# A change to a kernel

A Trainium2 kernel in Tile. Each change is traced through the code before it is run; then its result is given, and at the end why.

## The inputs

From the reference program:

~~~python
D_MODEL = 1024
BATCH = 1
SEQ = 1024
DEPTH = 1
N_META = 16
HGRN_HEAD_V = 128
HGRN_WIDTH = D_MODEL // 2
HGRN_HEADS = HGRN_WIDTH // HGRN_HEAD_V
HGRN_EXPAND = 128
HGRN_KDIM = HGRN_HEADS * HGRN_EXPAND
CHUNK = 64
POOL_WINDOWS = (2, 4, 8, 16)
POOL_GROUPS = len(POOL_WINDOWS)
POOL_WIDTH = D_MODEL // 2
POOL_GROUP_DIM = POOL_WIDTH // POOL_GROUPS
D_FF = 2816
CONV_WIDTH = 3
EPS = 1e-6
LOG_FLOOR = 1e-30
SPLITS = (HGRN_KDIM, HGRN_KDIM, HGRN_WIDTH, HGRN_WIDTH, POOL_WIDTH, D_MODEL, D_MODEL)
IN_COLS = sum(SPLITS)
kernel_name = "hybrid_hgrn2_pool_convffn_trunk"
_drawn_inputs = setup_inputs
def setup_inputs(seed: int = 0) -> dict:
    key = jax.random.key(seed)
    ks = jax.random.split(key, 24)
    nrm = lambda k, shape, s: jax.random.normal(k, shape, jnp.float32) * s
    gain = lambda k, shape: 1.0 + nrm(k, shape, 0.05)
    return {
        "x": nrm(ks[0], (BATCH, SEQ, D_MODEL), 1.0),
        "meta_tokens": nrm(ks[1], (N_META, D_MODEL), 1.0),
        "mix_norm_pre": gain(ks[2], (DEPTH, D_MODEL)),
        "mix_norm_post": gain(ks[3], (DEPTH, D_MODEL)),
        "w_in": nrm(ks[4], (DEPTH, D_MODEL, IN_COLS), D_MODEL ** -0.5),
        "hgrn_lower_bounds": nrm(ks[5], (DEPTH, HGRN_KDIM), 0.5),
        "hgrn_out_norm": gain(ks[6], (DEPTH, HGRN_WIDTH)),
        "w_branch_hgrn": nrm(ks[7], (DEPTH, HGRN_WIDTH, D_MODEL), HGRN_WIDTH ** -0.5),
        "pool_proj": nrm(ks[8], (DEPTH, POOL_GROUPS, POOL_GROUP_DIM, POOL_GROUP_DIM), POOL_GROUP_DIM ** -0.5),
        "pool_scale": gain(ks[9], (DEPTH, POOL_WIDTH)),
        "w_branch_pool": nrm(ks[10], (DEPTH, POOL_WIDTH, D_MODEL), POOL_WIDTH ** -0.5),
        "w_out": nrm(ks[11], (DEPTH, D_MODEL, D_MODEL), D_MODEL ** -0.5),
        "ffn_norm_pre": gain(ks[12], (DEPTH, D_MODEL)),
        "ffn_norm_post": gain(ks[13], (DEPTH, D_MODEL)),
        "ffn_w_gate": nrm(ks[14], (DEPTH, D_MODEL, D_FF), D_MODEL ** -0.5),
        "ffn_w_up": nrm(ks[15], (DEPTH, D_MODEL, D_FF), D_MODEL ** -0.5),
        "ffn_conv_w": nrm(ks[16], (DEPTH, CONV_WIDTH, D_FF), CONV_WIDTH ** -0.5),
        "ffn_conv_b": nrm(ks[17], (DEPTH, D_FF), 0.02),
        "ffn_w_down": nrm(ks[18], (DEPTH, D_FF, D_MODEL), D_FF ** -0.5),
    }
def setup_inputs(seed=0):
    import zlib
    import numpy as np
    out = dict(_drawn_inputs(seed))
    spreads = {}
    factors = {'ffn_conv_b': 4.908}
    for name, (base, spread) in spreads.items():
        noise = np.random.default_rng([zlib.crc32(name.encode()), seed]).standard_normal(out[name].shape)
        drawn = base * np.exp(spread * noise) if base else spread * noise
        out[name] = __import__('jax').numpy.asarray(drawn.astype(out[name].dtype))
    for name, factor in factors.items():
        out[name] = (out[name] * factor).astype(out[name].dtype)
    return out
~~~

## The kernel

This version passes the check below. Parts that the changes do not touch are left out, as marked.

~~~python
from contextlib import ExitStack
import concourse.bass as bass
import concourse.tile as tile
from concourse import mybir
from concourse.masks import make_identity
from concourse._compat import with_exitstack
F32 = mybir.dt.float32
F32R = mybir.dt.float32r
U8 = mybir.dt.uint8
AF = mybir.ActivationFunctionType
ALU = mybir.AluOpType
P = 128
D = 1024
SEQ = 1024
NM = 16
L = SEQ + NM
KD = D // P
HALO = 2
T0 = NM - HALO
TQ = L - T0
CW = TQ // 3
HEADS = 4
B = 32
NCH = 8
FF = 2816
KF = FF // P
POOL_WINDOWS = (2, 4, 8, 16)
EPS = 1e-6
LOG_FLOOR = 1e-30
LSPLIT = 2.0 ** -60
LUP = 2.0 ** 60
KT = 6
HT = 514
EARLY = 4
EARLY_G = 2
SUMS_AT = {5: (2,), 6: (2, 1), 8: (3,), 9: (1, 3), 10: (1, 4), 11: (4, 0), 12: (0, 0)}
FM_SLOTS = 24
NRAW = 3
ZA = 4
AHEAD = 3
ORDER = ("F0 c0 Q0 h0 F1 h0 c1 Q1 h0 h1 F2 h1 c2 h0 Q2 h1 h2 G2 h0 h1 h2 h0 F3 h0 h2 c3 PV0 h1 h2 h1 Q3 h3 h1 "
         "h3 h1 PV1 h3 sp0 PV2 h2 h3 sa1 sp1 sp2 PP0 h2 PV3 h2 h3 sp3 PP1 h0 G3 h3 PP2 h3 PP3 BB0 h2 BB1 BB2 "
         "sa2 BB3 h3 BB4 BB5 sa0 sa3 BA0 BA1 BB6 BA2 BB7 BA3 BA4 BA5 BA6 BA7")
POOLED = ("e1k.0 e1k.3 kdmul.2 kdmul.3 kdsub.2 lk32.1 lk4.1 lk64.0 lq16.1 lq16.3 lq32.0 lq32.1 lq32.2 lq4.0 "
          "lq64.0 lq64.3 lq8.0 lq8.1 lq8.2 osg.2 qsmul.2 qsmul.3 sub2.2 sub32.1 sub4.1 sub8.1 sub8.3 wBA2 wBA6 "
          "wBA7 wBB2 wF0 wF2 wF3 wPP2 wPV0 wPV1 wPV2 wPV3 wQ0 wQ1 wQ3").split()
TRUNC = False
CH_ALL = [(0, 348), (348, 346), (694, 346)]
CH_Q = [(0, CW), (CW, CW), (2 * CW, CW)]
@with_exitstack
def trunk_kernel(ctx: ExitStack, tc: tile.TileContext, x, meta_tokens, mix_norm_pre,
                 mix_norm_post, w_in, hgrn_lower_bounds, hgrn_out_norm, w_branch_hgrn,
                 pool_proj, pool_scale, w_branch_pool, w_out, ffn_norm_pre, ffn_norm_post,
                 ffn_w_gate, ffn_w_up, ffn_conv_w, ffn_conv_b, ffn_w_down, out):
    nc = tc.nc
    act, dve, pool_e, pe = nc.scalar, nc.vector, nc.gpsimd, nc.tensor
    cnt = [0]
    const = ctx.enter_context(tc.tile_pool(name="const", bufs=1))
    upool = ctx.enter_context(tc.tile_pool(name="upool", bufs=2))
    wst = ctx.enter_context(tc.tile_pool(name="wst", bufs=3))
    sm = ctx.enter_context(tc.tile_pool(name="sm", bufs=4))
    PSUM = bass.MemoryType.PSUM
    stage = {}
    def open_pool(key, bufs, space=bass.MemoryType.SB):
        stage[key] = ExitStack()
        cnt[0] += 1
        stage[key, "p"] = stage[key].enter_context(
            tc.tile_pool(name=f"{key}{cnt[0]}", bufs=bufs, space=space, reuse_waits="tile"))
    def close_pool(*keys):
        for key in keys:
            stage[key].close()
    dram = ctx.enter_context(tc.tile_pool(name="dram", bufs=1, space=bass.MemoryType.DRAM))
    def nm(s):
        cnt[0] += 1
        return f"{s}_{cnt[0]}"
    def slot(n, dtype=F32, name="s"):
        return stage["fm", "p"].tile([P, n], dtype, tag="fm", name=nm(name), padded_shape=[P, L])
    def ubig(dtype, name, n=KD * L):
        return upool.tile([P, n], dtype, tag="u", name=nm(name), padded_shape=[P, KD * L])
    def bank(name="ps"):
        return stage["ps", "p"].tile([P, 512], F32, tag="ps", name=nm(name))
    def pair(name):
        return stage["pf", "p"].tile([P, 1024], F32, tag="pf", name=nm(name))
    def pair_banks(name="pt"):
        t = pair(name)
        return t[:, :512], t[:, 512:]
    def wraw_tile():
        return wst.tile([P, 1024], F32, tag="wraw", name=nm("wraw"), bufs=NRAW)
    def small(shape, name, tag, bufs=4):
        return sm.tile(shape, F32, tag=tag, name=nm(name), bufs=bufs)
    def rr(a):
        return a.bitcast(F32)
    open_pool("fm", FM_SLOTS)
    open_pool("ps", 8, PSUM)
    eps_t = const.tile([P, 1], F32, name="eps_t")
    dve.memset(eps_t, EPS)
    act.activation(small([P, 1], "std", "ns"), eps_t, AF.Sqrt)
    ident = const.tile([P, P], F32, name="ident")
    make_identity(nc, ident)
    onesm = const.tile([P, P], F32, name="onesm")
    pool_e.memset(onesm, 1.0 / P)
    def gain_bc(src, name):
        t = slot(D, name=name)
        nc.sync.dma_start(t, src[0].partition_broadcast(P))
        return t
    def wsplit(src, n_k, n_c, eng=dve):
        raw = wst.tile([P, n_k * n_c], F32, tag="wraw", name=nm("wraw"), bufs=NRAW, padded_shape=[P, 1024])
        nc.sync.dma_start(raw.rearrange("p (k c) -> p k c", k=n_k), src)
        hi = wst.tile([P, n_k * n_c], F32R, tag="whi", name=nm("whi"), padded_shape=[P, 1024])
        lo = wst.tile([P, n_k * n_c], F32R, tag="wlo", name=nm("wlo"), padded_shape=[P, 1024])
        act.copy(hi, raw)
        eng.tensor_tensor(lo, raw, rr(hi), ALU.subtract)
        return (hi.rearrange("p (k c) -> p k c", k=n_k), lo.rearrange("p (k c) -> p k c", k=n_k))
    class Loader:
        def __init__(self, srcs, get=wsplit):
            self.srcs, self.get, self.got, self.at = srcs, get, [], 0
            self.ahead()
        def ahead(self):
            while len(self.got) < min(len(self.srcs), self.at + AHEAD):
                self.got.append(self.get(*self.srcs[len(self.got)]))
        def next(self):
            self.at += 1
            return self.got[self.at - 1]
    def wblock(w, k0, n_k, c0, n_c):
        return w[k0 * P : (k0 + n_k) * P, c0 : c0 + n_c].rearrange("(k p) c -> p k c", p=P)
    def mm3(ps, a, b, first, last):
        (ahi, alo), (bhi, blo) = a, b
        pe.matmul(ps, ahi, bhi, start=first, stop=False)
        pe.matmul(ps, ahi, blo, start=False, stop=False)
        pe.matmul(ps, alo, bhi, start=False, stop=last)
    def proj(w, col, n_k, xs, chunks, ws=None, name="pj"):
        if ws is None:
            ws = wsplit(wblock(w, 0, n_k, col, P), n_k, P)
        whi, wlo = ws
        banks = [bank(name) for _ in chunks]
        for k in range(n_k):
            for (lo, n), ps in zip(chunks, banks):
                xhi, xlo = xs(k, lo, n)
                pe.matmul(ps[:, :n], whi[:, k, :], xhi, start=(k == 0), stop=False)
                pe.matmul(ps[:, :n], whi[:, k, :], xlo, start=False, stop=False)
            for (lo, n), ps in zip(chunks, banks):
                xhi, _ = xs(k, lo, n)
                pe.matmul(ps[:, :n], wlo[:, k, :], xhi, start=False, stop=(k == n_k - 1))
        return banks
    class Strassen:
        ORDER = ("P1", "P2", "P6", "P5", "P3", "P7", "P4")
        MOVING = dict(P1="b11", P2="b21", P3="b22", P4="t4", P5="t1", P6="t2", P7="t3")
        def __init__(self, units, run, early, quarters, span, put, whole):
            self.units, self.run, self.early, self.bq = units, run, early, quarters
            self.span, self.put, self.whole = span, put, whole
            self.raws, self.sums, self.p1s, self.halves = {}, {}, {}, {}
            self.seq = []
            for e in range(0, early, 2):
                self.seq += [(e, "P1"), (e + 1, "P1"), (e, "P2"), (e + 1, "P2")]
            for u in run:
                self.seq += [(u, p) for p in self.ORDER if u >= early or p not in ("P1", "P2")]
            self.got, self.at, self.prompt = [], 0, []
        def ahead(self, n):
            while len(self.got) < min(len(self.seq), self.at + n):
                i = len(self.got)
                if i % 2 == 0:
                    self.hi = wst.tile([P, 1024], F32R, tag="whi", name=nm("whi"))
                    self.lo = wst.tile([P, 1024], F32R, tag="wlo", name=nm("wlo"))
                hi, lo = (t[:, (i % 2) * 512 : (i % 2) * 512 + 512].rearrange("p (k c) -> p k c", k=4)
                          for t in (self.hi, self.lo))
                src = self.operand(*self.seq[i])
                act.copy(hi, src)
                (pool_e if 4 <= i < 2 * self.early else dve).tensor_tensor(lo, src, rr(hi), ALU.subtract)
                self.got.append((hi, lo))
        def load_first(self, u):
            w, c = self.units[u]
            t = wraw_tile()
            nc.sync.dma_start(t.rearrange("p (k c) -> p k c", k=KD), wblock(w, 0, KD, c, P))
            v = t.rearrange("p (k c) -> p k c", k=KD)
            self.raws[u, "first"] = (v[:, :4], v[:, 4:])
        def load_unit(self, u):
            if (u, "raw") in self.raws:
                return
            w, c = self.units[u]
            ab = []
            for h in range(2):
                t = wraw_tile()
                v = t.rearrange("p (k c) -> p k c", k=4)
                self.loaded = nc.sync.dma_start(v, wblock(w, 4 * h, 4, c, 2 * P))
                ab.append(v)
            a11, a21, a12, a22 = ab[0][:, :, :P], ab[0][:, :, P:], ab[1][:, :, :P], ab[1][:, :, P:]
            self.raws[u, "raw"] = (a11, a12, a22)
            sa, sb = slot(1024, name="swa"), slot(1024, name="swb")
            s1, s2, s3, s4 = (t[:, i * 512 : (i + 1) * 512].rearrange("p (k c) -> p k c", k=4)
                              for t in (sa, sb) for i in range(2))
            pool_e.tensor_tensor(s1, a21, a22, ALU.add)
            pool_e.tensor_tensor(s2, s1, a11, ALU.subtract)
            pool_e.tensor_tensor(s3, a11, a21, ALU.subtract)
            pool_e.tensor_tensor(s4, a12, s2, ALU.subtract)
            self.sums[u] = (s1, s2, s3, s4)
        def operand(self, u, p):
            if (u, "first") in self.raws and p in ("P1", "P2"):
                return self.raws[u, "first"][p == "P2"]
            if p in ("P1", "P2", "P4"):
                return self.raws[u, "raw"][("P1", "P2", "P4").index(p)]
            return self.sums[u][("P5", "P6", "P7", "P3").index(p)]
        def product(self, u, p, then=None):
            assert self.seq[self.at] == (u, p)
            x = pair(p)
            self.at += 1
            whi, wlo = self.got[self.at - 1]
            q = self.MOVING[p]
            c0, o0, n = self.span(u)
            cuts = [(c0, o0, 512 - o0), (c0 + 512 - o0, 512, n - 512 + o0)][: 1 + (n + o0 > 512)]
            for k in range(4):
                xh, xl = (self.bq[q + h][k * len(self.bq[q + h]) // 4] for h in "hl")
                kk = k % xh.shape[1]
                xh, xl = xh[:, kk, :], xl[:, kk, :]
                for c, o, w in cuts:
                    pe.matmul(x[:, o : o + w], whi[:, k, :], xh[:, c : c + w], start=(k == 0), stop=False)
                    pe.matmul(x[:, o : o + w], whi[:, k, :], xl[:, c : c + w], start=False, stop=False)
                for c, o, w in cuts:
                    pe.matmul(x[:, o : o + w], wlo[:, k, :], xh[:, c : c + w], start=False, stop=(k == 3))
            x = x[:, o0 : o0 + n]
            if then and self.prompt:
                then(x)
                self.ahead(self.prompt.pop(0) - self.at)
                return x
            self.ahead(4)
            if then:
                then(x)
            return x
        def half(self, key, i, n, name):
            if key not in self.halves:
                self.halves[key] = slot(2 * HT, name=name)
            return self.halves[key][:, i * HT : i * HT + n]
        def begin(self):
            self.load_first(0)
            self.load_first(1)
            self.ahead(4)
            self.load_first(2)
            self.load_first(3)
        def first(self, u):
            n = self.span(u)[2]
            key = (("e", u // 2), u % 2) if u < self.early else (("u", u), 0)
            self.p1s[u] = self.half(*key, n, "p1")
            return (lambda: self.product(u, "P1", lambda x: act.copy(self.p1s[u], x)),
                    lambda: self.product(u, "P2", lambda x: self.put(u, 0, 0, self.p1s[u], x)))
        def start_pair(self, e):
            p = [self.first(e + i) for i in range(2)]
            if e + 2 >= self.early:
                self.load_unit(self.run[0])
            return p
        def rest(self, u):
            u2 = self.p1s[u]
            dve.tensor_tensor(u2, u2, self.product(u, "P6"), ALU.add)
            x5 = self.product(u, "P5")
            self.put(u, 0, 1, u2, x5, self.product(u, "P3"))
            self.whole(u, 0)
            dve.tensor_tensor(u2, u2, self.product(u, "P7"), ALU.add)
            self.put(u, 1, 1, u2, x5)
            self.put(u, 1, 0, u2, self.product(u, "P4"))
            self.whole(u, 1)
        def finish(self):
            for i, u in enumerate(self.run):
                if i + 1 < len(self.run):
                    self.load_unit(self.run[i + 1])
                if u >= self.early:
                    for f in self.first(u):
                        f()
                self.rest(u)
    def halves_tmp(n):
        t = slot(8 * n, name=nm("tt"))
        return [t[:, i * 4 * n : (i + 1) * 4 * n].rearrange("p (k t) -> p k t", k=4) for i in range(2)]
    def parts(q, d, bq):
        n = 4 // len(bq[q])
        return [(slice(i * n, (i + 1) * n), t[:, :, d]) for i, t in enumerate(bq[q])]
    def put(q, src, d, eng, bq=None):
        for (ks, hi), (_, lo) in zip(parts(q + "h", d, bq or fq), parts(q + "l", d, bq or fq)):
            act.copy(hi, src[:, ks])
            eng.tensor_tensor(lo, src[:, ks], rr(hi), ALU.subtract)
    def row_rstd(ssq, rows, tag):
        std = small([P, 1], "std", tag + "s")
        act.activation(std[:rows], ssq[:rows], AF.Sqrt, bias=eps_t[:rows], scale=1.0 / D)
        rstd = small([P, 1], "rstd", tag + "r")
        dve.reciprocal(rstd[:rows], std[:rows])
        return rstd
    def norm_steps(row, rows, gbc):
        ssq = small([P, 1], "ssq", "nq")
        un = slot(D, name="un")
        act.activation(un[:rows], row[:rows], AF.Square, accum_out=ssq[:rows])
        rstd = row_rstd(ssq, rows, "n")
        yield un
        for j in range(2):
            n = slice(j * 512, (j + 1) * 512)
            dve.scalar_tensor_tensor(un[:rows, n], row[:rows, n], rstd[:rows], gbc[:rows, n], ALU.mult, ALU.mult)
            yield un
    def norm_rows(row, rows, gbc):
        return list(norm_steps(row, rows, gbc))[-1]
    def feature_steps(un, rows, uhi, ulo, t_at, more=None):
        for j in range(2):
            pt = bank("pt")
# ... lines 298 to 308 left out
    def to_features(*args):
        for _ in feature_steps(*args):
            pass
# ... lines 312 to 314 left out
    WIN = w_in[0]
    CQ, CF, CI, CG, CV, CA, CB = 0, 512, 1024, 1536, 2048, 2560, 3584
    row_tiles = [(0, NM)] + [(NM + P * i, P) for i in range(NCH)]
    def load_row(t0, rows):
        row = slot(D, name="row")
        src = meta_tokens[:, :] if t0 == 0 else x[0, t0 - NM : t0 - NM + rows, :]
        nc.sync.dma_start(row[:rows], src)
        return row
    def load_wi(j):
        raw = slot(1024, name="wiraw")
        nc.sync.dma_start(raw.rearrange("p (k c) -> p k c", k=2), wblock(WIN, 2 * j, 2, CI, 512))
        return raw
# ... lines 327 to 333 left out
    NPR = 4 * KF + 3 * HEADS
    for at, n, src in ((0, 3 * KF, ffn_conv_w[0].rearrange("j (f p) -> (j f) p", p=P)),
                       (3 * KF, KF, ffn_conv_b[0].rearrange("(f p) -> f p", p=P)),
                       (4 * KF, HEADS, hgrn_lower_bounds[0].rearrange("(h p) -> h p", p=P)),
                       (4 * KF + HEADS, HEADS, hgrn_out_norm[0].rearrange("(h p) -> h p", p=P)),
                       (4 * KF + 2 * HEADS, HEADS, pool_scale[0].rearrange("(h p) -> h p", p=P))):
        nc.sync.dma_start(prow[at : at + n], src)
    par = const.tile([P, NPR], F32, name="par")
    cvw = par[:, : 3 * KF].rearrange("p (j f) -> p j f", j=3)
    cvb = par[:, 3 * KF : 4 * KF]
    lbt, ong, psc = (par[:, 4 * KF + i * HEADS : 4 * KF + (i + 1) * HEADS] for i in range(3))
    lb = const.tile([P, HEADS], F32, name="lb")
    oml = const.tile([P, HEADS], F32, name="oml")
    def params():
        pt = bank("pp")
        pe.transpose(pt[:, :NPR], prow[:NPR], ident[:NPR, :NPR])
        dve.tensor_copy(par, pt[:, :NPR])
        gam = const.tile([P, HEADS], F32, name="gam")
        gsum = const.tile([P, HEADS], F32, name="gsum")
        dve.tensor_tensor(gam, lbt, lbt, ALU.subtract)
        act.activation(gam, gam, AF.Exp)
        dve.reciprocal(gsum, gam)
        dve.tensor_tensor(gam, gam, gsum, ALU.mult)
        dve.tensor_tensor(lb, gam, gam, ALU.subtract)
        dve.tensor_scalar(lb, lb, 0.0, 1.0, ALU.max, ALU.min)
        dve.tensor_scalar(oml, lb, -1.0, 1.0, ALU.mult, ALU.add)
    again = const.tile([P, L], U8, name="again")
    pool_e.memset(again, 1)
    pool_e.memset(again[:, 0:1], 0)
    pool_e.memset(again[:, NM:].rearrange("p (c t) -> p c t", c=NCH)[:, :, 0:1], 0)
    ones1 = slot(P, name="ones1")
    dve.memset(ones1[:1], 1.0)
    g1 = slot(D, name="g1")
    junk_bank = bank("pj")
    def warm(n):
        for _ in range(n):
            pe.matmul(junk_bank[:, :P], onesm, ident, start=True, stop=True)
    warm(2)
    gps = [bank("pg1") for _ in range(2)]
    for j in range(2):
        pe.matmul(gps[j], ones1[:1], g1row[:1, j * 512 : (j + 1) * 512], start=True, stop=True)
    wi = []
    def split_wi(raw):
        if len(wi) < 3:
            hi, lo = (wst.tile([P, 1024], F32R, tag=t, name=nm(t)) for t in ("whi", "wlo"))
        else:
            hi, lo = slot(1024, F32R, "wihi"), slot(1024, F32R, "wilo")
        act.copy(hi, raw)
        dve.tensor_tensor(lo, raw, rr(hi), ALU.subtract)
        wi.append((hi, lo))
    def v_mm(ps, t0, k):
        hi, lo = wi[k // 2]
        c = slice((k % 2) * 512, (k % 2) * 512 + 512)
        mm3(ps[:, :], (uhi[:, k, t0 : t0 + P], ulo[:, k, t0 : t0 + P]), (hi[:, c], lo[:, c]), k == 0, k == KD - 1)
    def v_out(ps, t0):
        if t0 == 0:
            act.copy(vmeta[:NM], ps[:NM, :])
        else:
            v = slot(512, name="v")
            act.copy(v, ps)
            nc.sync.dma_start(vd[(t0 - NM) // P], v)
    uns = {}
    def v_norm(i):
        if i < len(vtiles):
            uns[i] = norm_rows(rows_in[i], vtiles[i][1], g1)
    t12 = {}
    def sums_of(t0):
        a = slice(t0 - 512, t0 - 512 + P)
        t1, t2 = t12[a.start] = halves_tmp(P)
        def more(j, src):
            if j == 0:
                dve.tensor_tensor(t1, src, rr(uhi[:, :4, a]), ALU.subtract)
                dve.tensor_tensor(t1, t1, rr(ulo[:, :4, a]), ALU.subtract)
            else:
                dve.tensor_tensor(t2, src, t1, ALU.subtract)
        return more
    def v_feat(i):
        if i < len(vtiles):
            t0, rows = vtiles[i]
            to_features(uns[i], rows, uhi, ulo, t0, sums_of(t0) if t0 >= NM + 5 * P else None)
    vd = dram.tile([NCH, P, 512], F32, name="vscr")
    vmeta = const.tile([P, 512], F32, name="vmeta")
    LEVELS = (2, 4, 8, 16)
    masks = {}
    mbase = const.tile([P, B], U8, name="mbase")
    mtmps = slot(P + len(LEVELS) * P // 2, name="mtmps")
    mtmp = mtmps[:, :P]
    def own_blocks(dst, src, n):
        for i in range(P // B):
            r = slice(i * B, (i + 1) * B)
            pool_e.tensor_copy(dst[r], src[r, i * n : (i + 1) * n])
    pool_e.memset(mtmp, 1.0)
    pool_e.affine_select(out=mtmp, in_=mtmp, compare_op=ALU.is_ge, fill=0.0, base=0,
                         pattern=[[-2, P // 2], [0, 2]], channel_multiplier=1)
    pool_e.affine_select(out=mtmp, in_=mtmp, compare_op=ALU.is_ge, fill=0.0, base=0,
                         pattern=[[2, P // 2], [1, 2]], channel_multiplier=-1)
    own_blocks(mbase, mtmp, B)
    for i, h in enumerate(LEVELS):
        mt = mtmps[:, P + i * P // 2 : P + (i + 1) * P // 2]
        pool_e.memset(mt, 1.0)
        pool_e.affine_select(out=mt, in_=mt, compare_op=ALU.is_ge, fill=0.0, base=0,
                             pattern=[[-2 * h, P // (2 * h)], [0, h]], channel_multiplier=1)
        pool_e.affine_select(out=mt, in_=mt, compare_op=ALU.is_ge, fill=0.0, base=h - 1,
                             pattern=[[2 * h, P // (2 * h)], [0, h]], channel_multiplier=-1)
        masks[h] = const.tile([P, B // 2], U8, name=f"mask{h}")
        own_blocks(masks[h], mt, B // 2)
    def V(c, h):
        return heads[h]["v"][:, c * P : (c + 1) * P]
    def u_all(k, lo, n):
        return uhi[:, k, lo : lo + n], ulo[:, k, lo : lo + n]
    def u_q(k, lo, n):
        return uhi[:, k, T0 + lo : T0 + lo + n], ulo[:, k, T0 + lo : T0 + lo + n]
    def blocks(t, lo, h):
        return t[:, lo:L].rearrange("p (b two h) -> p b two h", two=2, h=h)
    heads = [dict() for _ in range(HEADS)]
    def eng(op):
        return pool_e if op in POOLED else dve
    sgs = {}
    def post_f(h, pf):
        kk, b, f, f2 = slot(L, name="kk"), slot(L, name="b"), slot(L, name="f"), slot(L, name="f2")
        for (lo, n), ps in zip(CH_ALL, pf):
            act.activation(f[:, lo : lo + n], ps[:, :n], AF.Sigmoid)
            act.activation(kk[:, lo : lo + n], ps[:, :n], AF.Sigmoid, scale=-1.0)
        return lambda: chain_f(h, kk, b, f, f2)
    def chain_f(h, kk, b, f, f2):
        dve.tensor_scalar(f, f, oml[:, h : h + 1], lb[:, h : h + 1], ALU.mult, ALU.add)
        dve.tensor_scalar(f2, f, LOG_FLOOR, LSPLIT, ALU.max, ALU.min)
        dve.tensor_scalar(f, f, LSPLIT, None, ALU.max)
        act.activation(f2, f2, AF.Ln, scale=LUP)
        act.activation(f, f, AF.Ln)
        eng(f"lf.{h}").tensor_tensor(f, f, f2, ALU.add)
        dve.tensor_tensor_scan(b, again, f, 0.0, ALU.mult, ALU.add)
        heads[h].update(kk=kk, b=b, f=f)
    def post_q(h, pq):
        q = slot(L, name="q")
        for (lo, n), ps in zip(CH_ALL, pq):
            act.activation(q[:, lo : lo + n], ps[:, :n], AF.Copy, scale=oml[:, h : h + 1])
        heads[h]["q"] = q
    def head_steps(h):
        q, kk, b, lf = (heads[h][z] for z in ("q", "kk", "b", "f"))
        heads[h]["v"] = slot(NCH * P, name="vh")
        nc.sync.dma_start(heads[h]["v"].rearrange("p (c v) -> p c v", c=NCH),
                          vd[:, :, h * P : (h + 1) * P].rearrange("c p v -> p c v"))
        sc = slot(NCH * P, name="sc")
        scm = small([NM, NM], "scm", "scm", 2)
        pool_e.memset(sc, 0.0)
        near = small([P, NCH * B], "near", "near", 2)
        pool_e.memset(near, 0.0)
        pool_e.memset(scm, 0.0)
        def level_in(lv):
            lo = 0 if 2 * lv <= NM else NM
            nb = (L - lo) // (2 * lv)
            d = slot(L, name="d")
# ... lines 487 to 495 left out
        def level_mm(lv, qk):
            ps = bank("sl")
            half = lv >= B
            for c in range(NCH):
                t = NM + c * P
                if half:
                    for i in range(P // (2 * lv)):
                        s, n = t + 2 * lv * i, 2 * lv * i
# ... lines 504 to 506 left out
                for i in range(P // B):
                    own = qk[:, t + i * B : t + (i + 1) * B]
                    rhs = own.rearrange("p (b two h) -> p b two h", two=2, h=lv)[:, :, 1, :]
                    pe.matmul(ps[i * B : (i + 1) * B, c * B // 2 : (c + 1) * B // 2], own, rhs, start=True, stop=True)
            pm = None
            if 2 * lv <= NM:
                pm = bank("sm")
# ... lines 514 to 516 left out
        def level_out(lv, ps, pm):
            if lv >= B:
                o3 = sc.rearrange("p (c t) -> p c t", c=NCH)
                p3 = ps[:, : NCH * lv].rearrange("p (c h) -> p c h", c=NCH)
                for i in range(P // (2 * lv)):
                    n = 2 * lv * i
                    dve.tensor_copy(o3[n : n + lv, :, n + lv : n + 2 * lv], p3[n : n + lv])
                return
            n = B // 2
            dve.copy_predicated(near.rearrange("p (c b two h) -> p c b two h", c=NCH, two=2, h=lv)[:, :, :, 1, :],
                                masks[lv].rearrange("p (o b h) -> p o b h", o=1, h=lv).to_broadcast([P, NCH, n // lv, lv]),
                                ps[:, : NCH * n].rearrange("p (c b h) -> p c b h", c=NCH, h=lv))
            if pm is not None:
                dve.copy_predicated(scm.rearrange("p (b two h) -> p b two h", two=2, h=lv)[:, :, 1, :],
                                    masks[lv][:NM, : NM // 2].rearrange("p (b h) -> p b h", h=lv),
# ... lines 532 to 540 left out
        act.activation(qs, b, AF.Exp)
        for t0, n, w in ((0, 1, NM), (NM, NCH, P)):
            bc = b[:, t0 : t0 + n * w].rearrange("p (c t) -> p c t", t=w)
            kc = kd[:, t0 : t0 + n * w].rearrange("p (c t) -> p c t", t=w)
            eng(f"kdsub.{h}").tensor_tensor(kc, bc[:, :, w - 1 : w].to_broadcast([P, n, w]), bc, ALU.subtract)
        act.activation(kd, kd, AF.Exp)
        ebl = small([P, NCH], "ebl", "ebl", 2)
        act.activation(ebl.rearrange("p (c t) -> p c t", t=1),
                       b[:, NM:L].rearrange("p (c t) -> p c t", t=P)[:, :, P - 1 : P], AF.Exp)
# ... lines 550 to 628 left out
    sgd = dram.tile([EARLY_G, P, TQ], F32, name="gscr")
    def post_g(h, pg):
        sg = slot(TQ, name="sg")
        for (lo, n), ps in zip(CH_Q, pg):
            act.activation(sg[:, lo : lo + n], ps[:, :n], AF.Sigmoid)
        if h < EARLY_G:
            nc.sync.dma_start(sgd[h], sg)
        else:
            sgs[h] = sg
# ... lines 638 to 646 left out
        bufs = [s1, s2]
# ... lines 648 to 654 left out
    def pool_split(g):
        w = POOL_WINDOWS[g]
        cur, vp = pooled[g]
        if w > T0 + 1:
            c1 = small([P, 1], "c1", "c1", 2)
            dve.tensor_reduce(c1, vp[:, 0 : T0 + 1], mybir.AxisListType.X, ALU.add)
            dve.tensor_scalar(cur[:, T0 : T0 + 1], c1, float(w) / (T0 + 1), None, ALU.mult)
        dve.scalar_tensor_tensor(cur[:, T0:L], cur[:, T0:L], 1.0 / w, vp[:, T0:L], ALU.mult, ALU.subtract)
        pin[g] = split(cur[:, T0:L], "pl")
    def split(src, name):
        hi, lo_ = slot(TQ, F32R, name + "h"), slot(TQ, F32R, name + "l")
        act.copy(hi, src)
        dve.tensor_tensor(lo_, src, rr(hi), ALU.subtract)
        return hi, lo_
    def post_pp(g, pp):
        a, b_ = slot(TQ, F32R, "phi"), slot(TQ, F32R, "plo")
        for (lo, n), ps in zip(CH_Q, pp):
            act.activation(a[:, lo : lo + n], ps[:, :n], AF.Copy, scale=psc[:, g : g + 1])
            dve.scalar_tensor_tensor(b_[:, lo : lo + n], ps[:, :n], psc[:, g : g + 1], rr(a[:, lo : lo + n]),
                                     ALU.mult, ALU.subtract)
        phi[g], plo[g] = a, b_
    sas, sbs, z = {}, {}, {}
    sd = dram.tile([2 * KD, P, TQ], F32, name="sscr")
    def put_gate(u, i, h, a, b, c=None):
        g = slot(HT, name="sg")
        dve.tensor_tensor(g, a, b, ALU.add)
        if c is not None:
            dve.tensor_tensor(g, g, c, ALU.add)
        act.activation(g, g, AF.Sigmoid)
        if h == 0:
            nc.sync.dma_start(sd[2 * u + i, :, :HT], g)
        else:
            nc.sync.dma_start(sd[2 * u + i, :, HT:], g[:, HALO:])
    def load_gate(d, b, m):
        d[m] = slot(TQ, name="sa")
        nc.sync.dma_start(d[m], sd[b * KD + m])
    def post_branch(d, m, qa):
        for (lo, n), ps in zip(CH_Q, qa):
            dve.tensor_tensor(d[m][:, lo : lo + n], d[m][:, lo : lo + n], ps[:, :n], ALU.mult)
    ahl = {}
    def a_x(k, lo, n):
        return ahl[k][0][:, lo : lo + n], ahl[k][1][:, lo : lo + n]
    def p_x(k, lo, n):
        return phi[k][:, lo : lo + n], plo[k][:, lo : lo + n]
# ... lines 699 to 721 left out
    def two_halves(q):
        for h in "hl":
            gq[q + h] = [slot(2 * HT, F32R, q + h).rearrange("p (k t) -> p k t", k=2) for _ in range(2)]
# ... lines 725 to 752 left out
    E = mybir.EngineType
# ... lines 754 to 838 left out
    def split_z(c, k):
        zc = slot(2 * CW, F32R, "zc")
        zh, zl = zc[:, :CW], zc[:, CW:]
        act.copy(zh, z[k][:, c * CW : (c + 1) * CW])
        dve.tensor_tensor(zl, z[k][:, c * CW : (c + 1) * CW], rr(zh), ALU.subtract)
        return zh, zl
    z0 = []
    gens, after = {}, {}
# ... lines 847 to 869 left out
        after[kind, i] = post(banks)
# ... lines 871 to 876 left out
    hs = dram.tile([TQ, D], F32, name="hscr")
    close_pool("ps")
    open_pool("pf", 4, PSUM)
    Q = 4 * HT
    v1, v2 = ubig(F32R, "v1", 4 * Q), ubig(F32R, "v2", 4 * Q)
    fq = {}
# ... lines 883 to 885 left out
    def add_quarters(*names):
        for q in names:
            for h in "hl":
                fq[q + h] = [slot(2 * HT, F32R, q + h).rearrange("p (k t) -> p k t", k=2) for _ in range(2)]
    g2 = gain_bc(mix_norm_post, "g2")
    g3 = gain_bc(ffn_norm_pre, "g3")
    RT = CW // 3
    wlos = [dram.tile([P, D], F32, name=f"wlos{k}") for k in range(KD)]
    def wo_parts(c, k):
        if c == 0:
            hi, lo = wsplit(wblock(w_out[0], k, 1, 0, D), 1, D, pool_e)
            pool_e.dma_start(wlos[k], rr(lo[:, 0]))
            return hi, lo
        raw = wraw_tile()
        nc.sync.dma_start(raw, w_out[0][k * P : (k + 1) * P])
        hi, lo = (wst.tile([P, D], F32R, tag=t, name=nm(t)) for t in ("whi", "wlo"))
        nc.sync.dma_start(rr(lo), wlos[k])
        act.copy(hi, raw)
        return [t.rearrange("p (k c) -> p k c", k=1) for t in (hi, lo)]
    wo = Loader([(c, k) for c in range(3) for k in range(KD)], wo_parts)
    def by_rows(move):
        for r in (slice(0, RT - HALO), slice(RT - HALO, RT)):
            move(r)
    def load_res(t0):
        row = slot(D, name="row2")
        if t0 == 0:
            nc.sync.dma_start(row[:HALO], meta_tokens[T0:NM, :])
            nc.sync.dma_start(row[HALO:RT], x[0, 0 : RT - HALO, :])
        else:
            by_rows(lambda r: nc.sync.dma_start(row[r], x[0, t0 - HALO + r.start : t0 - HALO + r.stop, :]))
        return row
    def t_tmp(n, name):
        return slot(n, name=nm(name))
    def to_quarters(un, t_at, banks):
# ... lines 920 to 925 left out
        if n1:
            for src, q in zip(srcs, ("b11", "b21")):
                put(q, src[:, :, :n1], slice(t_at, t_at + n1), dve)
        f = max(0, HT - HALO - t_at)
        n2 = RT - f
# ... lines 931 to 939 left out
        dve.tensor_tensor(t2, c22, t1, ALU.subtract)
        put("t2", t2, d, dve)
        dve.tensor_tensor(c12, c22, c12, ALU.subtract)
        put("t1", t1, d, dve)
        put("b22", c22, d, pool_e)
        put("t3", c12, d, dve)
        negdiff(t2, t2, "b21", d)
        return lambda: put("t4", t2, d, pool_e)
    def combine(eng, dst, src, op, q, d):
        for h in "hl":
            for ks, t in parts(q + h, d, fq):
                eng.tensor_tensor(dst[:, ks], src[:, ks], rr(t), op)
            src = dst
    def negdiff(dst, src, q, d):
        pool_e.tensor_tensor(dst, rr(fq[q + "h"][0][:, :, d]), src, ALU.subtract)
        pool_e.tensor_tensor(dst, rr(fq[q + "l"][0][:, :, d]), dst, ALU.add)
    rows, z_at = {}, {}
    def next_z(n):
        for i in range(len(z_at), min(len(z_at) + n, 3 * KD)):
            z_at[i] = split_z(i // KD, i % KD)
    def mix_tile(c, k, w, x_, i):
        (whi, wlo), (zh, zl) = w, z_at[c * KD + k]
        t = slice(i * RT, (i + 1) * RT)
        for j in range(2):
            n = slice(j * 512, (j + 1) * 512)
            mm3(x_[:RT, n], (zh[:, t], zl[:, t]), (whi[:, 0, n], wlo[:, 0, n]), k == 0, k == KD - 1)
    class Rows:
        def __init__(self, c, tiles_):
            self.t0 = [c * CW + i * RT for i in range(3)]
            self.x, self.m, self.un, self.ssq = tiles_, [], [], []
        def take(self, i):
            m1, ssq = slot(D, name="m1"), small([P, 1], "ssq2", "mq", 6)
            junk = t_tmp(D, "junk")
            act.activation(junk[:RT], self.x[i][:RT], AF.Square, accum_out=ssq[:RT])
            dve.tensor_tensor(m1[:RT], self.x[i][:RT], g2[:RT], ALU.mult)
            self.m.append(m1)
            self.ssq.append(ssq)
        def add(self, i):
            m1, t0 = self.m[i], self.t0[i]
            rstd = row_rstd(self.ssq[i], RT, "m")
            dve.scalar_tensor_tensor(m1[:RT], m1[:RT], rstd[:RT], rows.pop(t0)[:RT], ALU.mult, ALU.add)
            by_rows(lambda r: nc.sync.dma_start(hs[t0 + r.start : t0 + r.stop, :], m1[r]))
        def norm(self, i):
            m1, ssq, un = self.m[i], small([P, 1], "ssq", "nq"), slot(D, name="un")
            act.activation(un[:RT], m1[:RT], AF.Square, accum_out=ssq[:RT])
            rstd = row_rstd(ssq, RT, "n")
            dve.scalar_tensor_tensor(un[:RT], m1[:RT], rstd[:RT], g3[:RT], ALU.mult, ALU.mult)
            self.un.append(un)
        def feat(self, i):
            return to_quarters(self.un[i], self.t0[i], pair_banks()) or (lambda: None)
    def load_rows(c):
        rows.update({c * CW + i * RT: load_res(c * CW + i * RT) for i in range(3)})
    WD = ffn_w_down[0]
    KH = KF // 2
    ysum = [dram.tile([P, 7, 512], F32, name=f"ysum{k}") for k in range(KH)]
    wsum = [dram.tile([P, 4, 512], F32, name=f"wsum{k}") for k in range(KH)]
    def store_y(m):
        y, k = ya_[m], m % KH
        s3 = slot(512, name="ys")
        pool_e.tensor_tensor(s3, y[:, 0], y[:, 1], ALU.add)
        if m < KH:
            nc.sync.dma_start(ysum[k][:, 0:2], y)
            nc.sync.dma_start(ysum[k][:, 3:6], s3.rearrange("p (o t) -> p o t", o=1).to_broadcast([P, 3, 512]))
        else:
            nc.sync.dma_start(ysum[k][:, 6], y[:, 0])
            nc.sync.dma_start(ysum[k][:, 2], y[:, 1])
            pool_e.dma_start(ysum[k][:, 1:4:2], y[:, 1:2].to_broadcast([P, 2, 512]), accum_op=ALU.add)
            pool_e.dma_start(ysum[k][:, 5], s3, accum_op=ALU.add)
    def sum_w(k):
        up_, dn = (WD[(KH * j + k) * P : (KH * j + k + 1) * P].rearrange("p (j c) -> p j c", j=2) for j in range(2))
        with tc.issue_after(ffn.loaded.ins):
            nc.sync.dma_start(wsum[k][:, 0:2], up_)
            nc.sync.dma_start(wsum[k][:, 2:4], dn)
        for n, (d, src) in enumerate(((0, up_[:, 1]), (1, dn[:, 1]), (3, wsum[k][:, 0]), (2, wsum[k][:, 3]))):
            later.append((tick[0] + (1, 1, 2, 3)[n], wsum[k][:, d], src))
    later, tick = [], [0]
    def add_later(all_=False):
        tick[0] += 1
        for e in [e for e in later if all_ or e[0] <= tick[0]]:
            later.remove(e)
            pool_e.dma_start(e[1], e[2], accum_op=ALU.add)
    UNITS = ([(j, 0) for j in range(EARLY)] + [(j, 1) for j in range(EARLY)]
             + [(j, up) for j in range(EARLY, KF // 2) for up in range(2)])
    RUN = [u for e in range(EARLY) for u in (e, e + EARLY)] + list(range(2 * EARLY, len(UNITS)))
    def span(up):
        return (2, 0, HT - 2) if up else (0, 254, HT)
    gs, ya_ = {}, {}
    def gate_tile(m):
        if m not in gs:
            gs[m] = slot(2 * HT, name="g").rearrange("p (h t) -> p h t", h=2)
        return gs[m]
    def conv(m):
        if m not in ya_:
            ya_[m] = slot(SEQ, name="y").rearrange("p (h t) -> p h t", h=2)
        g, a = gs[m], ya_[m]
        n = HT - HALO
        dve.tensor_scalar(a, g[:, :, 2 : 2 + n], cvw[:, 2, m : m + 1], cvb[:, m : m + 1], ALU.mult, ALU.add)
        for j in (1, 0):
            dve.scalar_tensor_tensor(a, g[:, :, j : j + n], cvw[:, j, m : m + 1], a, ALU.mult, ALU.add)
        act.activation(a, a, AF.Gelu_apprx_tanh)
    def put_ffn(u, i, h, a, b, c=None):
        j, up = UNITS[u]
        m = 2 * j + i
        d = ffn.half(("u", u), 1, HT - HALO, "w") if up else gate_tile(m)[:, h]
        dve.tensor_tensor(d, a, b, ALU.add)
        if c is not None:
            dve.tensor_tensor(d, d, c, ALU.add)
        if up and m < KH:
            dve.scalar_tensor_tensor(ya_[m][:, h], d, -1.0, ya_[m][:, h], ALU.mult, ALU.mult)
        elif up:
            dve.tensor_tensor(ya_[m][:, h], ya_[m][:, h], d, ALU.mult)
    def whole_ffn(u, i):
        j, up = UNITS[u]
        m = 2 * j + i
        add_later()
        if up:
            store_y(m)
        elif i == 0:
            sum_w(j)
        if not up:
            conv(m)
        if u == len(UNITS) - 2 and i == 1:
            for k in range(3):
                load_ops(0, k)
        if u == len(UNITS) - 1 and i == 0:
            preps[0] = prep(0, 0)
    ffn = Strassen([((ffn_w_up if up else ffn_w_gate)[0], 2 * j * P) for j, up in UNITS], RUN, EARLY, fq,
                   lambda u: span(UNITS[u][1]), put_ffn, whole_ffn)
    big, loads, preps, rot = [], {}, {}, [0]
    def next_rot():
        rot[0] += 1
        return rot[0] % 2
    def load_ops(s_, k):
        if (s_, k) in loads:
            return
        up_, dn = (WD[(KH * j + k) * P : (KH * j + k + 1) * P] for j in range(2))
        lft, rgt = slice(0, 512), slice(512, 1024)
        if s_ == 3:
            t = loads[s_, k] = wst.tile([P, 1024], F32, tag="wlo", name=nm("yw"))
            nc.sync.dma_start(t[:, lft], ysum[k][:, 6])
            nc.sync.dma_start(t[:, rgt], dn[:, lft])
            return
        if s_ == 0 and k < 3:
            y, w = slot(1024, name="yt"), wraw_tile() if k == 0 else slot(1024, name="wd")
        else:
            y, w = wst.tile([P, 1024], F32, tag="whi", name=nm("yt")), wraw_tile()
        e = 2 * s_
        nc.sync.dma_start(y, ysum[k][:, e : e + 2].rearrange("p e c -> p (e c)"))
        if s_ == 1:
            nc.sync.dma_start(w, wsum[k][:, 2:4].rearrange("p e c -> p (e c)"))
        else:
            nc.sync.dma_start(w[:, rgt if s_ == 0 else lft], wsum[k][:, s_ // 2])
            nc.sync.dma_start(w[:, lft if s_ == 0 else rgt], up_[:, lft] if s_ == 0 else dn[:, rgt])
        loads[s_, k] = (y, w)
    def cut(hi, lo, src):
        act.copy(hi, src)
        dve.tensor_tensor(lo, src, rr(hi), ALU.subtract)
    def prep(s_, k):
        if not big:
            big.append(ubig(F32, "acc", 8 * SEQ).rearrange("p (k c) -> p k c", k=8))
            big.append(ubig(F32R, "rot", 8 * SEQ).rearrange("p (k c) -> p k c", k=8))
        load_ops(s_, k)
        y, w = loads.pop((s_, k))
        i = next_rot()
        yh, yl, wh, wl = (big[1][:, 2 * j + i, :] for j in range(4))
        cut(wh, wl, w)
        cut(yh, yl, y)
        return [((yh[:, h], yl[:, h]), (wh[:, h], wl[:, h])) for h in (slice(0, 512), slice(512, 1024))]
    z_at.update(enumerate(z0))
    last, t4s = None, []
    load_rows(0)
    with tc.manual_schedule(engines={E.PE, E.Activation, E.DVE, E.Pool}):
        for c in range(3):
            tiles_ = [pair("pm") for _ in range(3)]
            own = Rows(c, tiles_)
            for k in range(KD if c < 2 else KD - 3):
                w = wo.next()
                for i in range(3):
# ... lines 1118 to 1122 left out
                next_z(1)
                if k == 0 and c > 0:
                    load_rows(c)
                if last:
                    if k < 2:
                        last.norm(k + 1)
                    if k in (2, 3, 4):
                        if c == 2 and k == 3:
                            add_quarters("t2", "t3", "t4")
                        t4s.append(last.feat(k - 2))
                    if k > 4 and t4s:
                        t4s.pop(0)()
            if c < 2:
# ... lines 1136 to 1139 left out
                last = own
        ffn.load_first(0)
        ffn.load_first(1)
        ffn.load_first(2)
        ws = [wo.next() for _ in range(3)]
        for i in range(3):
            for k in range(KD - 3, KD):
                mix_tile(2, k, ws[k - KD + 3], tiles_[i], i)
            own.take(i)
            if i == 0:
                own.add(0)
                t4s.pop(0)
                t4s.pop(0)()
            if i == 1:
                ffn.ahead(2)
                own.norm(0)
                own.add(1)
        ffn.ahead(4)
        ffn.load_first(3)
        ffn.prompt = [5, 6, 8, 8, 8, 10, 10, 11]
        p = [ffn.first(e) for e in range(EARLY)]
        p[0][0]()
        own.norm(1)
        own.add(2)
        p[1][0]()
        own.norm(2)
        p[0][1]()
        ffn.load_unit(RUN[0])
        t4s.append(own.feat(0))
        p[1][1]()
        t4s.append(own.feat(1))
        p[2][0]()
        p[3][0]()
        t4s.append(own.feat(2))
        p[2][1]()
        p[3][1]()
        for f in t4s:
            f()
    with tc.manual_schedule(engines={E.Pool}):
        ffn.finish()
        add_later(True)
    close_pool("pf")
    open_pool("ps", 8, PSUM)
    g4 = gain_bc(ffn_norm_post, "g4")
    ssq4 = const.tile([P, 2, NCH], F32, name="ssq4")
    NT = NCH // 2
    def acc(i):
        return [big[0][:, 2 * i + t // 2, (t % 2) * 512 : (t % 2) * 512 + 512] for t in range(NT)]
    u2, c21, c12, c11 = (acc(i) for i in range(4))
    c22 = u2
    def multiply(banks, ops, first, last, tiles=range(NT)):
        (yh, yl), (wh, wl) = ops
        for t in tiles:
            tt = slice(t * P, (t + 1) * P)
            mm3(banks[t], (yh[:, tt], yl[:, tt]), (wh, wl), first, last)
    def prep_last(k, hold):
        load_ops(3, k)
        if hold:
            hi, lo = slot(1024, F32R, "yh"), slot(1024, F32R, "yl")
        else:
            i = next_rot()
            hi, lo = big[1][:, i, :], big[1][:, 2 + i, :]
        cut(hi, lo, loads.pop((3, k)))
        held[k] = (hi[:, :512], lo[:, :512]), (hi[:, 512:], lo[:, 512:])
    items = [(s_, k) for s_ in range(3) for k in range(KH)]
    held = {}
    def ahead(at):
        for i in range(at, min(at + 3, len(items))):
            load_ops(*items[i])
        if at < len(items):
            preps[at] = prep(*items[at])
    hrow = {}
    def load_h(t):
        hrow[t] = slot(D, name="hrow")
        nc.sync.dma_start(hrow[t], hs[HALO + t * P : HALO + (t + 1) * P, :])
    def half_norm(src, t, j):
        act.activation(junk, src, AF.Square, accum_out=ssq4[:, j, t : t + 1])
        dve.tensor_tensor(src, src, g4[:, j * 512 : (j + 1) * 512], ALU.mult)
        if j == 1:
            dve.tensor_scalar(ssq4[:, 1, t : t + 1], ssq4[:, 1, t : t + 1], 1.0 / D, EPS, ALU.mult, ALU.add)
    def finish(t, left, right):
        std = small([P, 1], "std", "fstd")
        act.activation(std, ssq4[:, 0, t : t + 1], AF.Sqrt, bias=ssq4[:, 1, t : t + 1], scale=1.0 / D)
        rstd = small([P, 1], "rstd", "frstd")
        dve.reciprocal(rstd, std)
        row = hrow[t]
        for j, src in enumerate((left, right)):
            n = slice(j * 512, (j + 1) * 512)
            dve.scalar_tensor_tensor(row[:, n], src, rstd, row[:, n], ALU.mult, ALU.add)
            nc.sync.dma_start(out[0, t * P : (t + 1) * P, n], row[:, n])
    early = [(k, True) for k in list(range(KT, KH - 2)) + list(range(KT))]
    ahead(1)
    for s_ in range(3):
        banks = [[bank("pd") for _ in range(NT)] for _ in range(2)]
        for k in range(KH):
# ... lines 1235 to 1237 left out
            ahead(at + 2)
            if at >= 3 and early and at % 3 == 0:
                load_ops(3, early[0][0])
            if at >= 3 and early and at % 3 == 1:
                prep_last(*early.pop(0))
            if s_ == 2 and k in (KH - 6, KH - 4):
                for t in ((0, 1) if k == KH - 6 else (2, 3)):
                    load_h(NT + t)
            if s_ == 2 and k == KH - 3:
                load_ops(3, KH - 2)
                load_ops(3, KH - 1)
        pa, pb = banks
        for t in range(NT):
# ... lines 1251 to 1253 left out
            elif s_ == 1:
                dve.tensor_tensor(u2[t], pb[t], c11[t], ALU.subtract)
                dve.tensor_tensor(c21[t], pa[t], u2[t], ALU.subtract)
                pool_e.tensor_tensor(c12[t], c12[t], u2[t], ALU.subtract)
            else:
                dve.scalar_tensor_tensor(c22[t], c12[t], -1.0, pa[t], ALU.mult, ALU.subtract)
                dve.tensor_tensor(c21[t], c21[t], pa[t], ALU.add)
# ... lines 1261 to 1283 left out
_INS = ["x", "meta_tokens", "mix_norm_pre", "mix_norm_post", "w_in", "hgrn_lower_bounds", "hgrn_out_norm",
        "w_branch_hgrn", "pool_proj", "pool_scale", "w_branch_pool", "w_out", "ffn_norm_pre", "ffn_norm_post",
        "ffn_w_gate", "ffn_w_up", "ffn_conv_w", "ffn_conv_b", "ffn_w_down"]
_OUTS = [((1, SEQ, D), "float32")]
def kernel(**inputs):
# ... lines 1289 to 1295 left out
    for name in _INS:
        a = _np.ascontiguousarray(inputs[name])
        arrays[f"in_{name}_dram"] = a
        args.append(nc.dram_tensor(f"in_{name}_dram", a.shape, _mybir.dt.from_np(a.dtype), kind="ExternalInput").ap())
    for i, (shape, dtype) in enumerate(_OUTS):
        dt = _mybir.dt.from_np(_np.dtype(dtype))
        args.append(nc.dram_tensor(f"out_{i}_dram", shape, dt, kind="ExternalOutput").ap())
# ... lines 1303 to 1308 left out
~~~

## The check

Each version is built for the chip and then run in the instruction-level simulator with its race detector on. The run must end, and the outputs must be finite and agree with the reference within bounds. A version can fail by a data race, a semaphore race, a deadlock, NaN or inf, wrong values, a read of memory that it has not written, or a refusal by the build. The simulator fills memory that was never written with NaN and refuses most reads of bytes that still belong to an earlier tile. Tile gives a tile its slot at its first write; tiles of one tag take their slots in the order in which the code first writes them, while other ready work may be reordered; a deadlock over slots is found when the kernel is built. The race detector takes semaphore waits and drains, with what follows from them, as order. Queue order serves between TensorE's matmuls and transposes, except in the row-tile case below; on another engine it does not order a compute instruction's write after an earlier compute instruction's read, whatever the distance. It also counts as data races, when nothing orders them, two engines on one PSUM bank and 32-partition quadrant, reads included; two matmuls from different row tiles of one tiling mode into one bank and quadrant; and two Pool instructions in which different Q7 cores both read or both write the same 16 partitions, the cores being counted from each operand's start partition. A wait on an engine's compute instruction covers its earlier compute instructions. Most reads of SBUF or PSUM bytes last written under another tensor's name are refused, padding included.

## Change 1, to the kernel above

~~~diff
--- before.py
+++ after.py
@@ -32,6 +32,7 @@
 KT = 6
 HT = 514
 EARLY = 4
+EARLY_F = 6
 EARLY_G = 2
 SUMS_AT = {5: (2,), 6: (2, 1), 8: (3,), 9: (1, 3), 10: (1, 4), 11: (4, 0), 12: (0, 0)}
 FM_SLOTS = 24
@@ -145,9 +146,9 @@
     class Strassen:
         ORDER = ("P1", "P2", "P6", "P5", "P3", "P7", "P4")
         MOVING = dict(P1="b11", P2="b21", P3="b22", P4="t4", P5="t1", P6="t2", P7="t3")
-        def __init__(self, units, run, early, quarters, span, put, whole):
+        def __init__(self, units, run, early, quarters, span, put, whole, keep=None):
             self.units, self.run, self.early, self.bq = units, run, early, quarters
-            self.span, self.put, self.whole = span, put, whole
+            self.span, self.put, self.whole, self.keep = span, put, whole, keep
             self.raws, self.sums, self.p1s, self.halves = {}, {}, {}, {}
             self.seq = []
             for e in range(0, early, 2):
@@ -238,7 +239,7 @@
         def first(self, u):
             n = self.span(u)[2]
             key = (("e", u // 2), u % 2) if u < self.early else (("u", u), 0)
-            self.p1s[u] = self.half(*key, n, "p1")
+            self.p1s[u] = self.keep(u) if self.keep and u < self.early else self.half(*key, n, "p1")
             return (lambda: self.product(u, "P1", lambda x: act.copy(self.p1s[u], x)),
                     lambda: self.product(u, "P2", lambda x: self.put(u, 0, 0, self.p1s[u], x)))
         def start_pair(self, e):
@@ -247,8 +248,10 @@
                 self.load_unit(self.run[0])
             return p
         def rest(self, u):
-            u2 = self.p1s[u]
-            dve.tensor_tensor(u2, u2, self.product(u, "P6"), ALU.add)
+            p1 = u2 = self.p1s[u]
+            if self.keep and u < self.early:
+                u2 = self.half(("u", u), 0, self.span(u)[2], "p1")
+            dve.tensor_tensor(u2, p1, self.product(u, "P6"), ALU.add)
             x5 = self.product(u, "P5")
             self.put(u, 0, 1, u2, x5, self.product(u, "P3"))
             self.whole(u, 0)
@@ -357,10 +360,6 @@
         dve.tensor_tensor(lb, gam, gam, ALU.subtract)
         dve.tensor_scalar(lb, lb, 0.0, 1.0, ALU.max, ALU.min)
         dve.tensor_scalar(oml, lb, -1.0, 1.0, ALU.mult, ALU.add)
-    again = const.tile([P, L], U8, name="again")
-    pool_e.memset(again, 1)
-    pool_e.memset(again[:, 0:1], 0)
-    pool_e.memset(again[:, NM:].rearrange("p (c t) -> p c t", c=NCH)[:, :, 0:1], 0)
     ones1 = slot(P, name="ones1")
     dve.memset(ones1[:1], 1.0)
     g1 = slot(D, name="g1")
@@ -437,6 +436,10 @@
                              pattern=[[2 * h, P // (2 * h)], [0, h]], channel_multiplier=-1)
         masks[h] = const.tile([P, B // 2], U8, name=f"mask{h}")
         own_blocks(masks[h], mt, B // 2)
+    again = const.tile([P, L], U8, name="again")
+    pool_e.memset(again, 1)
+    pool_e.memset(again[:, 0:1], 0)
+    pool_e.memset(again[:, NM:].rearrange("p (c t) -> p c t", c=NCH)[:, :, 0:1], 0)
     def V(c, h):
         return heads[h]["v"][:, c * P : (c + 1) * P]
     def u_all(k, lo, n):
@@ -1018,9 +1021,9 @@
         for e in [e for e in later if all_ or e[0] <= tick[0]]:
             later.remove(e)
             pool_e.dma_start(e[1], e[2], accum_op=ALU.add)
-    UNITS = ([(j, 0) for j in range(EARLY)] + [(j, 1) for j in range(EARLY)]
-             + [(j, up) for j in range(EARLY, KF // 2) for up in range(2)])
-    RUN = [u for e in range(EARLY) for u in (e, e + EARLY)] + list(range(2 * EARLY, len(UNITS)))
+    UNITS = ([(j, 0) for j in range(EARLY_F)] + [(j, 1) for j in range(EARLY_F)]
+             + [(j, up) for j in range(EARLY_F, KF // 2) for up in range(2)])
+    RUN = [u for e in range(EARLY_F) for u in (e, e + EARLY_F)] + list(range(2 * EARLY_F, len(UNITS)))
     def span(up):
         return (2, 0, HT - 2) if up else (0, 254, HT)
     gs, ya_ = {}, {}
@@ -1063,8 +1066,9 @@
                 load_ops(0, k)
         if u == len(UNITS) - 1 and i == 0:
             preps[0] = prep(0, 0)
-    ffn = Strassen([((ffn_w_up if up else ffn_w_gate)[0], 2 * j * P) for j, up in UNITS], RUN, EARLY, fq,
-                   lambda u: span(UNITS[u][1]), put_ffn, whole_ffn)
+    ffn = Strassen([((ffn_w_up if up else ffn_w_gate)[0], 2 * j * P) for j, up in UNITS], RUN, EARLY_F, fq,
+                   lambda u: span(UNITS[u][1]), put_ffn, whole_ffn,
+                   lambda u: gate_tile(2 * UNITS[u][0])[:, 1])
     big, loads, preps, rot = [], {}, {}, [0]
     def next_rot():
         rot[0] += 1
@@ -1156,15 +1160,16 @@
                 own.add(1)
         ffn.ahead(4)
         ffn.load_first(3)
-        ffn.prompt = [5, 6, 8, 8, 8, 10, 10, 11]
-        p = [ffn.first(e) for e in range(EARLY)]
+        ffn.prompt = [5, 6, 8, 8, 8, 10, 10, 12, 13, 14, 15, 15]
+        p = [ffn.first(e) for e in range(EARLY_F)]
         p[0][0]()
         own.norm(1)
         own.add(2)
         p[1][0]()
         own.norm(2)
         p[0][1]()
-        ffn.load_unit(RUN[0])
+        ffn.load_first(4)
+        ffn.load_first(5)
         t4s.append(own.feat(0))
         p[1][1]()
         t4s.append(own.feat(1))
@@ -1173,6 +1178,11 @@
         t4s.append(own.feat(2))
         p[2][1]()
         p[3][1]()
+        ffn.load_unit(RUN[0])
+        p[4][0]()
+        p[5][0]()
+        p[4][1]()
+        p[5][1]()
         for f in t4s:
             f()
     with tc.manual_schedule(engines={E.Pool}):
~~~

### Trace

1. Hunks in order.
   - New constant `EARLY_F = 6`.
   - `Strassen.__init__` gains `keep=None`.
   - `first` puts an early unit's P1 in `self.keep(u)` instead of a shared "e" half (tag `fm`).
   - `rest` writes `u2` to a new half `("u", u)` for kept units.
   - The `again` tile and its three Pool memsets move below the masks.
   - `UNITS` and `RUN` use 6 early gate units.
   - The `ffn` constructor gets 6 and `gate_tile(2j)[:, 1]` as `keep`.
   - The early phase has a 12-entry `prompt`, `load_first(4)` and `(5)` (tag `wraw`), a later `load_unit(RUN[0])`, and products for units 4 and 5 (tags `pf`, `whi`, `wlo`).

2. Does `assert self.seq[self.at] == (u, p)` hold? With early 6, `seq` opens (0,P1)(1,P1)(0,P2)(1,P2), (2,P1)(3,P1)(2,P2)(3,P2), (4,P1)(5,P1)(4,P2)(5,P2). The calls run p0P1, p1P1, p0P2, p1P2, p2P1, p3P1, p2P2, p3P2, p4P1, p5P1, p4P2, p5P2. They match, and index 12 is (0,P6), the first product of `rest(0)`. There are twelve `then` calls and twelve `prompt` entries, so none is left for `finish`.

3. Is `got` long enough, with its operand known? `ahead(prompt - at)` makes the prompt value an absolute target: 5, 6, 8, 8, 8, 10, 10, 12, 13, 14, 15, 15 after calls 1 to 12.
   - Call 9 reads `got[8]`, made after call 6. Call 12 reads `got[11]`, made after call 8. `rest(0)` reads `got[12]`, made after call 9.
   - Indices 8 and 9 need `raws[4,"first"]` and `raws[5,"first"]`, loaded after call 3.
   - Index 12 needs `sums[0]`. `load_unit(RUN[0])` now stands after call 8 and before call 9, so the entry exists. No KeyError arises.

4. Can `whi`/`wlo` (3 slots, two indices per tile) block? Pair p reuses the slot of pair p-3.
   - Call 3 reaches pair 3, needing the matmuls of indices 0 and 1, issued in calls 1 and 2.
   - Call 6 needs pair 1 (indices 2 and 3), call 8 pair 2 (4 and 5), call 9 pair 3 (6 and 7), call 11 pair 4 (8 and 9).
   - `rest(0)` P6 goes to target 17, pair 8, needing indices 10 and 11, issued in calls 11 and 12.
   
   Every needed matmul precedes the writer, so PE, in its fixed order, never waits on a later PE instruction.

5. Can `wraw` (3 slots) block? The tiles go firsts 0, 1, 2, 3, 4, 5, then two for `load_unit(0)`, then two for unit 6.
   - First 4 takes first 1's slot, read at indices 1 and 3. First 5 takes first 2's, read at 4 and 6, made by call 3.
   - `load_unit(0)` takes those of firsts 3 (indices 5, 7) and 4 (8, 10). All are split by call 8.
   - Unit 6 takes first 5's (9, 11) and `ab[0]` of unit 0, which only the Pool sums read, because unit 0's P1 and P2 came from "first".
   - Next, `load_unit(1)` takes `ab[1]` of unit 0. Its P4 is index 16, split under target 17 inside `rest(0)`. It also takes `ab[0]` of unit 6, whose P1 is index 17, split before `rest(0)` ends (target 21).
   
   Each reader is in the code ahead of the slot's next writer.

6. Does keeping P1 in `gate_tile(2j)[:, 1]` destroy a value? `first` copies x, 514 wide, to `g[:, 1]`, itself [P, 514]; the call with P2 writes `g[:, 0]` from `g[:, 1]` and PSUM. In `rest`, `dve.tensor_tensor(u2, p1, self.product(u, "P6"), ALU.add)` is the last reader of P1. Only then does `self.put(u, 0, 1, u2, x5, ...)` write `gate_tile(2j)[:, 1]`, from `u2`. `gate_tile(2j)` is reached for i = 0 only; i = 1 uses 2j+1. `conv(2j)` runs in `whole(u, 0)`, with both halves final. The new write after a read is on one tracked tile, so Tile orders it.

7. Is `u2` legal and written first? `half(("u", u), 0, 514, "p1")` is a view of a `2 * HT` slot, first written whole by that DVE add of one SBUF and one PSUM input. Kept units are gates 0 to 5, so key `("u", u)` is not used for "w" by them. Up units start at 6 and keep their own path. Without `keep`, `p1 = u2` and the old code remains for the other Strassen.

8. Is tag `fm` (24 slots) still enough? `t2`, `t3`, `t4` hold 3*2*2 = 12.
   - At the end of the early phase the old code held two "e" slots, four g and two sums = 8. The new code holds six g and two sums = 8, with the same three deferred `t4s` temporaries. At `feat(0)` to `feat(2)` the new code holds fewer (2, 2, 4 against 4, 5, 6). What `to_quarters` allocates itself is partly left out, but it is unaltered.
   - Entering `rest(0)`: 12 + 6 + 2 + 2 (unit 6's sums) = 22, against 12 + 4 + 2 + 2 + 2 = 22 before.

9. Does the extra `u2` slot break `rest(0)`? It makes 23, y0 makes 24, and `gate_tile(1)` would make 25. Unit 0's two sums slots are read last at index 15 (P7), split under the target 17 in P6. Those splits depend only on matmuls of indices 8 to 11. They free two slots whatever g1 does, and `conv(0)` frees g0. Nothing waits in a circle.
   - At `load_unit(1)`: 12 + sums of unit 6 (2) + five g + y0, y1 = 21, plus 2 = 23, against 23 in the old version.
   - Unit 6's half makes 24; its sums are all split at its P6, before `ys` asks. For later units one g goes each time, so the count falls: at `rest(1)`, 12 + 4 + 5 + 1 = 22 once the first y tiles are stored.

10. Do Pool's fixed order and PSUM hold? `4 <= i < 2 * self.early` sends lo splits 4 to 11 to Pool, SBUF only. Splits 8 and 9 come after `feat(0)` and `feat(1)`; their whi needs PE matmuls already issued. The unit 0 sums follow, then the final `t4s`, and no PE product before `rest` needs `t4`. Units 4 and 5 take `pf` pairs, each emptied by the ACT copy or the DVE add directly after it. No extra pair stays live.

11. Does the new order change the feed-forward bookkeeping? `RUN` is 0, 6, 1, 7, …, 5, 11, 12, …, 21, so j still rises with gate before up. Thus `store_y` still stores `ysum[k]` for m < 11 before accumulating m = 11 + k. `len(UNITS)` = 12 + 10 = 22, and units 20 and 21 are (10,0) and (10,1) for the `load_ops` and `prep` triggers. `ffn.loaded` is set before the first `sum_w`.

12. Is `again` still written before it is read? The one printed reader is `dve.tensor_tensor_scan(b, again, f, ...)` in `chain_f`, run by jobs scheduled below the new place. The name is bound before any call there, and the three memsets keep their order in one tile. The preceding `own_blocks` writes `masks[16]`, another tile. The Trainium skill says that consecutive Pool instructions are no barrier between Q7 cores (page "GPSIMD Engine Reference"). So is there an overlap: does `again` share bytes with that write? It is a separate single-buffer `const` tile, so no byte passes between the cores. Later DVE readers get Tile's wait.

13. Weighing: sequence, operand loads and the rings of three close by counting. The riskiest new access is the reuse of `g[:, 1]` for P1, closed by `u2` being computed before `put(u, 0, 1, ...)`. Next is the `fm` budget, closed by the sums slots freed at index 15. The forecast is a pass; the remaining doubt lies in slot pressure beside partly unseen `to_quarters`.

Verdict before the run: it passes the check (chance of passing: 86 in 100).

### Result

The version passed the check. It also gave the right result on a Trainium2 chip.

## Why change 1 passed

A near version deadlocked:

~~~text
DeadlockException: Deadlock detected!
Tile p1_1018_7477 (needed by I-7869, InstTensorCopy from kernel.py::243) is waiting for a slot of tag 'fm' of pool 'fm1' (bufs=24); all of that tag's slots are held by g_1034_7584, g_1045_7652, g_1061_7799, g_1063_7826, p1_1016_7475, p1_1017_7476, swa_1068_7838, swb_1069_7839, t2h_963_7258, t2h_964_7259, t2l_965_7260, t2l_966_7261, t3h_967_7262, t3h_968_7263, t3l_969_7264, t3l_970_7265, t4h_971_7266, t4h_972_7267, t4l_973_7268, t4l_974_7269, tt_1040_1041_7605, tt_1047_1048_7663, tt_1056_1057_7752, tt_984_985_7338.
[cut]
~~~

From that version to this one:

~~~diff
--- before.py
+++ after.py
@@ -147,7 +147,7 @@
         ORDER = ("P1", "P2", "P6", "P5", "P3", "P7", "P4")
         MOVING = dict(P1="b11", P2="b21", P3="b22", P4="t4", P5="t1", P6="t2", P7="t3")
-        def __init__(self, units, run, early, quarters, span, put, whole):
+        def __init__(self, units, run, early, quarters, span, put, whole, keep=None):
             self.units, self.run, self.early, self.bq = units, run, early, quarters
-            self.span, self.put, self.whole = span, put, whole
+            self.span, self.put, self.whole, self.keep = span, put, whole, keep
             self.raws, self.sums, self.p1s, self.halves = {}, {}, {}, {}
             self.seq = []
@@ -240,5 +240,5 @@
             n = self.span(u)[2]
             key = (("e", u // 2), u % 2) if u < self.early else (("u", u), 0)
-            self.p1s[u] = self.half(*key, n, "p1")
+            self.p1s[u] = self.keep(u) if self.keep and u < self.early else self.half(*key, n, "p1")
             return (lambda: self.product(u, "P1", lambda x: act.copy(self.p1s[u], x)),
                     lambda: self.product(u, "P2", lambda x: self.put(u, 0, 0, self.p1s[u], x)))
@@ -249,6 +249,8 @@
             return p
         def rest(self, u):
-            u2 = self.p1s[u]
-            dve.tensor_tensor(u2, u2, self.product(u, "P6"), ALU.add)
+            p1 = u2 = self.p1s[u]
+            if self.keep and u < self.early:
+                u2 = self.half(("u", u), 0, self.span(u)[2], "p1")
+            dve.tensor_tensor(u2, p1, self.product(u, "P6"), ALU.add)
             x5 = self.product(u, "P5")
             self.put(u, 0, 1, u2, x5, self.product(u, "P3"))
@@ -1066,5 +1068,6 @@
             preps[0] = prep(0, 0)
     ffn = Strassen([((ffn_w_up if up else ffn_w_gate)[0], 2 * j * P) for j, up in UNITS], RUN, EARLY_F, fq,
-                   lambda u: span(UNITS[u][1]), put_ffn, whole_ffn)
+                   lambda u: span(UNITS[u][1]), put_ffn, whole_ffn,
+                   lambda u: gate_tile(2 * UNITS[u][0])[:, 1])
     big, loads, preps, rot = [], {}, {}, [0]
     def next_rot():
~~~

The tightest place is the slot count of tag `fm` in the early phase.

In the near version unit 4's `act.copy(self.p1s[u], x)` needs a third shared half, `p1_1018_7477`. The message lists 24 holders: twelve t2/t3/t4 quarters, two p1, four g, two sums (`swa`, `swb`) and four `tt` temporaries.

The `tt` slots wait for the deferred t4 puts in `for f in t4s`. Those begin with `act.copy`, behind the waiting copy in ACT's manual order. The p1 and g tiles are freed only in `rest`, later still, so the wait closes on itself.

The change puts P1 into `gate_tile(2 * UNITS[u][0])[:, 1]`, half of a tile that P2 needs anyway. No p1 slot exists then: 12 + 4 g + 2 + 4 = 22 before unit 4. Units 4 and 5 make 23 and 24, exactly the limit, until `for f in t4s` frees four.

The data stay right because `rest` computes `u2` into its own half before `self.put(u, 0, 1, ...)` overwrites `g[:, 1]`. The deciding rule, that a tile waits for a slot of its tag, comes from the message.

The trace in hindsight. The forecast was right. Step 8 decided it, through the count of "six g and two sums = 8", but it gave no total at the tight point.

Step 8 is false in "the same three deferred `t4s` temporaries": there are four. For c = 2 the loop stops at k = 4, so three are appended and none run there; two are popped at i = 0, one stays, and three more follow. The message lists four `tt`. The total is thus 12 + 8 + 4 = 24, with nothing spare. Step 13's doubt over `to_quarters`, partly left out, is settled by the pass.

To carry over. When more units are started ahead of deferred work that frees slots, add up every holder of the tag at the last first write before that work, deferred temporaries included.
